# A change to a kernel

A Trainium2 kernel in raw Bass. Each change is traced through the code before it is run; then its result is given, and at the end why.

## The inputs

From the reference program:

~~~python
D_MODEL = 1024
BATCH = 1
SEQ = 1024
DEPTH = 1
DEC_BATCH = 1
DEC_SEQ = 32
PAST_LEN = 1024
CHUNK = 64
HA = 8
DKA = 128
DVA = 128
CONV_W = 4
QK_A = HA * DKA
VA = HA * DVA
C_CONV = 2 * QK_A + VA
HB = 8
DHB = 64
WB = HB * DHB
BAND_CHUNKS = 8
BAND_PAST = BAND_CHUNKS * CHUNK
REL_MIN = -(CHUNK - 1)
REL_MAX = 128
N_REL = REL_MAX - REL_MIN + 1
O_Z = C_CONV
O_B = O_Z + VA
O_A = O_B + HA
O_QKV_B = O_A + HA
O_GATE = O_QKV_B + 3 * WB
N_IN = O_GATE + 2 * D_MODEL
N_GROUPS = 4
EXP_PER_GROUP = 4
N_EXPERTS = N_GROUPS * EXP_PER_GROUP
D_EXPERT = 256
TOP_K = 2
ALPHA = (2 * DEPTH) ** 0.25
BETA_INIT = (8 * DEPTH) ** -0.25
LN_EPS = 1e-5
RMS_EPS = 1e-6
kernel_name = 'hybrid_streaming_encoder_step'
~~~

The reference program's inputs, by name, type and shape:

~~~text
x_prompt: float32 [1, 1024, 1024]
x_sample: float32 [1, 32, 1024]
c_prompt: float32 [1, 1024]
c_sample: float32 [1, 1024]
state_conv_a: float32 [1, 1, 3, 3072]
state_gdn: float32 [1, 1, 8, 128, 128]
cache_k_b: float32 [1, 1, 512, 8, 64]
cache_v_b: float32 [1, 1, 512, 8, 64]
ln_in_g: float32 [1024]
ln_in_b: float32 [1024]
w_mod: float32 [1, 1024, 6144]
b_mod: float32 [1, 6144]
w_in: float32 [1, 1024, 7696]
conv_w: float32 [1, 4, 3072]
a_log: float32 [1, 8]
dt_bias: float32 [1, 8]
gdn_norm_w: float32 [1, 128]
rel_bias: float32 [1, 8, 192]
w_up_a: float32 [1, 1024, 1024]
w_up_b: float32 [1, 512, 1024]
w_out: float32 [1, 1024, 1024]
ln1_g: float32 [1, 1024]
ln1_b: float32 [1, 1024]
w_rg: float32 [1, 1024, 4]
b_rg: float32 [1, 4]
w_re: float32 [1, 1024, 16]
b_re: float32 [1, 16]
w_gate_e: float32 [1, 16, 1024, 256]
w_up_e: float32 [1, 16, 1024, 256]
w_down_e: float32 [1, 16, 256, 1024]
ln2_g: float32 [1, 1024]
ln2_b: float32 [1, 1024]
~~~

## The kernel

This version passes the check below. Parts that the changes do not touch are left out, as marked.

~~~python
from contextlib import ExitStack
import numpy as np
import concourse.bass as bass
from concourse import mybir
F32 = mybir.dt.float32
F32R = mybir.dt.float32r
ALU = mybir.AluOpType
ACT = mybir.ActivationFunctionType
AX = mybir.AxisListType
P = 128
D = 1024
KD = D // P
PR = 1024
SR = 32
ROWS = PR + SR
TILES = PR // P + 1
PAD = TILES * P
# ... lines 18 to 20 left out
HA = 8
# ... lines 22 to 28 left out
DHB = 64
PAIRS = HB // 2
BAND = 512
# ... lines 32 to 35 left out
DE = 256
# ... lines 37 to 44 left out
RMS_EPS = 1e-6
L2_EPS = 1e-6
C_ID, C_CUM, C_ONE, C_NEG, C_M16, C_MOFF, C_CH0, C_CH1, C_BLK, C_VAL, C_SUM, C_IOTA = range(12)
NCONST = 12
V_ORDER, V_THR, V_CHUNK, V_PAIR = 16, 20, 32, 72
Q_G, Q_CUM, Q_NBETA, Q_BETA, Q_NBEG, Q_KD, Q_GL0, Q_GL1 = range(8)
# ... lines 51 to 53 left out
class Chain:
    def __init__(self, eng, sem, base=0):
        self.eng, self.sem, self.base, self.n = eng, sem, base, 0
    def mark(self, ins):
        ins.then_inc(self.sem, 1)
        self.n += 1
    def wait(self, n=None):
        self.eng.wait_ge(self.sem, self.base + (self.n if n is None else n))
    def link(self, ins):
        self.mark(ins)
        self.wait()
def flat2(ap):
    return ap.rearrange("p a b -> p (a b)")
class Core:
# ... lines 68 to 74 left out
    def sem(self, name):
# ... lines 76 to 101 left out
def phase_entry(nc, c):
# ... lines 103 to 111 left out
    with ExitStack() as ctx:
# ... lines 113 to 146 left out
        with nc.Block() as block:
# ... lines 148 to 251 left out
            def _(pe):
                def turn(t):
                    rows = rows_of(t)
# ... lines 255 to 330 left out
                for t in range(TILES):
                    rows = rows_of(t)
# ... lines 333 to 337 left out
            def _(dve):
# ... lines 339 to 379 left out
                def weights(w):
                    dve.wait_ge(g_high, w + 1)
                    hi, lo = c.w2[w]
                    dve.tensor_tensor(lo[:, :, :], c.wraw[:, :, :], plain(hi[:, :, :]), ALU.subtract).then_inc(g_split, 1)
                def low(k):
                    if k in BY_SCALAR:
                        dve.wait_ge(hi_done, BY_SCALAR.index(k) + 1)
                    else:
                        dve.wait_ge(hi_v, BY_VECTOR.index(k) + 1)
                    hi, lo = (m[:, k, :] for m in c.hT)
                    dve.tensor_tensor(lo, xT[:, k, :], plain(hi), ALU.subtract).then_inc(lo_done, 1)
# ... lines 391 to 433 left out
def phase_deltanet(nc, c):
    d = c.d
    G3 = 3
    LEAD_TAKE, EARLIER = 3, 16
    NGRP = TILES // G3
    W3 = G3 * P
    NCHUNK = TILES
    LAG = KD * NJ // 2
    HALF = 16
    BS = 2 * HALF
    RPB = P // BS
    QB, KB, VB, ZB = range(4)
    jobs = [(0, KB), (0, QB), (0, VB)]
    first_job = {}
    for h in range(-1, HA):
# ... lines 449 to 481 stand in the diff
    use, count = {}, [0] * NGRP
    for h in range(-1, HA):
        a = h + 1
        order = ([] if a == HA else ["KK", "SQ", "T_K"]) + \
# ... lines 486 to 492 left out
    with ExitStack() as ctx:
# ... lines 494 to 502 left out
        yat = buf("yat", [P, PAD])
        Dm, EG, ET, C, TT, kt, kd, PT, bv = (buf(n, [P, PAD]) for n in
                                             ("Dm", "EG", "ET", "C", "TT", "kt", "kd", "PT", "bv"))
        RT, R = (buf(n, [P, TILES * HB2]) for n in ("RT", "R"))
        HALVES = (slice(0, HB2), slice(HB2, P))
        qd, ks = buf("qd", [P, PAD]), buf("ks", [P, PAD])
        WZ = TILES * HB2
        NB, CR = C[:, 0:WZ], C[:, WZ:2 * WZ]
        Z1, Z2, XL = qd[:, 0:WZ], qd[:, WZ:2 * WZ], NB
        IV, sqq = bv[:, 0:WZ], kt
        blk = buf("blk", [P, BS, BS])
        blkT = buf("blkT", [P, TILES, BS])
        X = buf("X", [P, BS, BS])
# ... lines 516 to 521 left out
        obuf = buf("obuf", [P, TILES, P])
        S = [buf(f"S{i}", [P, P]) for i in range(2)]
        Ssam = buf("Ssam", [P, 2, P])
        u = buf("u", [P, 2, P])
        rest = buf("rest", [P, P])
# ... lines 527 to 529 left out
        col = buf("col", [P, 4, TILES])
        qe = buf("qe", [P, 2, TILES])
        ssq = buf("ssq", [P, 3, TILES])
        bank = [c.banks[:, i, :] for i in range(8)]
        pj, stg, ob, sw = (bank[0], bank[6]), bank[1:4], bank[4:6], bank[7]
        s = {n: c.sem("g_" + n) for n in (
# ... lines 536 to 542 stand in the diff
        def grp(m, g):
            return m[:, g * W3:(g + 1) * W3]
        def tl(m, t):
            return m[:, t * P:(t + 1) * P]
        def by_tile(m):
            return m[:, :].rearrange("p (t n) -> p t n", n=P)
        def hgrp(m, g):
            return m[:, g * G3 * HB2:(g + 1) * G3 * HB2]
        def hl(m, b, t):
            return m[HALVES[b], t * HB2:(t + 1) * HB2]
        def hby(m):
            return m[:, :].rearrange("p (t n) -> p t n", n=HB2)
        def grp3(m, g):
            return grp(m, g).rearrange("p (t n) -> p t n", n=P)
        def tok(h, q):
            return c.tok[:, h, q, :]
        def halves(ap):
            return ap.rearrange("p (t n) -> p t n", n=HB2)
        def take_from(eng, a, stage, g):
            eng.wait_ge(full[g], use[a, stage, g] + 1)
            return stg[g]
        def evacuated(eng, a, stage):
            for g in range(NGRP):
                eng.wait_ge(free[g], use[a, stage, g] + 1)
# ... lines 567 to 571 left out
        with nc.Block() as block:
            @block.sync
            def _(sp):
# ... lines 575 to 582 left out
                def rows(a):
# ... lines 584 to 620 left out
            def _(act):
# ... lines 622 to 653 left out
                def tap(a, b):
                    act.wait_ge(s["pj_taken"], 2 + NJ * (jobs.index((a, b)) + 1))
                    if a > 0:
                        last = "T_V" if b == VB else "QK"
                        act.wait_ge(full[NGRP - 1], use[a - 1, last, NGRP - 1] + 1)
                        if b == QB:
                            act.wait_ge(s["eq"], a)
                    act.activation(f[b][:, 0:CONVW], raw[b][:, 0:CONVW], ACT.Copy,
                                   scale=cw[:, a, b, 0:1]).then_inc(s["tap"], 1)
# ... lines 663 to 669 left out
                def prep(a):
# ... lines 671 to 676 left out
                    act.activation(Dm[:, :], Dm[:, :], ACT.Exp).then_inc(s["dm"], 1)
# ... lines 678 to 688 left out
                    yield
                    act.wait_ge(s["cols"], a + 1)
                    act.activation(col[:, 1, :], col[:, 0, :], ACT.Sqrt).then_inc(s["rk"], 1)
                    if a > 0:
# ... lines 693 to 699 stand in the diff
                    yield
                    act.wait_ge(s["x_done"], a + 1)
                    for r in range(RPB):
                        x = act.activation(hby(RT)[r * BS:(r + 1) * BS, :, r % 2 * BS:(r % 2 + 1) * BS],
                                           blkT[r * BS:(r + 1) * BS, :, :], ACT.Copy)
                    x.then_inc(s["rt"], 1)
# ... lines 706 to 709 left out
                def evacuate_upper(a, stage, dst):
                    up = HALVES[0]
                    for g in range(NGRP):
                        src = take_from(act, a, stage, g)
                        act.activation(dst(g), src[up, 0:G3 * HB2].rearrange("p (t n) -> p t n", n=HB2),
                                       ACT.Copy).then_inc(free[g], 1)
                for i in range(2):
                    take(i)
                act.wait_ge(s["init"], 2)
# ... lines 719 to 736 left out
                for h in range(-1, HA):
                    a, done = h + 1, 0
                    part = prep(a) if a < HA else iter(())
                    for n in range(SLOTS):
                        if h >= 0:
                            act.wait_ge(s["v"], NCHUNK * h + n + 1)
                            act.activation(u[:, n % 2, :], sw[:, 2 * P:3 * P], ACT.Copy).then_inc(s["u"], 1)
                        next(part, None)
                        if h >= 0:
                            r = rows_of(n)
# ... lines 747 to 753 stand in the diff
                            if i == 3 * NJ - 1:
                                tap(0, VB)
                        done = now
                    for _ in part:
# ... lines 758 to 768 stand in the diff
                                act.activation(ks[:, :], f[KB][:, :], ACT.Copy).then_inc(s["ks"], 1)
# ... lines 770 to 776 stand in the diff
                        for k in range(subs_done(h, done), subs_done(h, now)):
                            take(k)
                        done = now
            @block.gpsimd
            def _(pool):
                def low(w):
                    if w > NEXT:
                        return
                    pool.wait_ge(s["w_high"], w - EARLY + 1)
                    hi, lo = w2[w % 2]
                    pool.tensor_tensor(lo[:, :, :], wraw[:, :, :], plain(hi[:, :, :]), ALU.subtract).then_inc(s["w_split"], 1)
                def blocks(a):
                    pool.wait_ge(s["x_raw"], a + 1)
                    pool.memset(X[:, HALF:BS, 0:HALF], 0.0).then_inc(s["x_off"], 1)
                    pool.wait_ge(s["x_in"], 2 * (a + 1))
                    pool.memset(X[:, :, :].rearrange("p i j -> p (i j)")[:, 0:BS * BS:BS + 1], 1.0).then_inc(s["x_one"], 1)
                for m in (RT, R, TT):
                    pool.memset(m[:, :], 0.0)
                pool.memset(blk[:, :, :], 0.0).then_inc(s["init"], 1)
# ... lines 796 to 807 left out
            def _(pe):
# ... lines 809 to 824 left out
                def stage(a, name, mms, n=P):
                    for g in range(NGRP):
                        if use[a, name, g] > 0:
                            pe.wait_ge(free[g], use[a, name, g])
                        for t in range(G3 * g, G3 * g + G3):
                            mm = mms(t, stg[g][:, (t - G3 * g) * n:(t - G3 * g + 1) * n])
                        mm.then_inc(full[g], 1)
                def mul(lhsT, rhs):
                    return lambda t, out: pe.matmul(out, tl(lhsT, t), tl(rhs, t), start=True, stop=True)
                def corner(lhsT, rhs, out, b):
                    return pe.matmul(out[HALVES[b], 0:HB2], lhsT, rhs, start=True, stop=True)
# ... lines 836 to 840 left out
                    return both
                def inverses(t, out):
                    mul2(CR, Z2)(t, out)
# ... lines 844 to 850 stand in the diff
                    return lambda t, out: pe.transpose(out, tl(m, t), c.consts[:, C_ID, :])
                def norms(a):
                    pe.wait_ge(s["sq"], a + 1)
                    pe.wait_ge(free[1], use[a, "SQ", 1])
                    for t in range(TILES):
                        for rows in HALVES:
                            mm = pe.matmul(stg[1][rows, t:t + 1], tl(sqq, t)[:, rows], c.consts[:, C_ONE, 0:1], start=True, stop=True)
# ... lines 858 to 867 stand in the diff
                    norms(a)
                    yield
                    stage(a, "T_K", turn(f[KB]))
                    yield
                def second(h, a, name):
                    if name == "T_O":
                        if h >= 0:
                            pe.wait_ge(s["on"], h + 1)
# ... lines 876 to 880 left out
                    if name == "C":
                        pe.wait_ge(s["nt"], 2 * (a + 1))
                        pe.wait_ge(s["r"], a + 1)
                        stage(a, "C", mul2(NB, R), HB2)
                    if name == "Z1":
                        pe.wait_ge(s["rt"], a + 1)
                        stage(a, "Z1", mul2(CR, RT), HB2)
                    if name == "Z2":
                        stage(a, "Z2", mul2(CR, Z1), HB2)
# ... lines 890 to 896 stand in the diff
                    if name == "TX":
                        stage(a, "TX", upper, HB2)
                    if name == "QK":
                        stage(a, "QK", mul(f[KB], f[QB]))
                fill = products(range(1, len(jobs)))
                run(fill, 2 * KD)
                pe.wait_ge(s["init"], 2)
# ... lines 904 to 915 left out
                for h in range(-1, HA):
                    a = h + 1
                    part = prep(a) if a < HA else iter(())
                    for n in range(SLOTS):
                        fills = slot_steps(h, n)
                        if h < 0:
                            run(fill, sum(fills))
                            next(part, None)
# ... lines 924 to 930 stand in the diff
                            evacuated(pe, h, "QK")
                            pe.wait_ge(s["S"], NCHUNK * h)
                        else:
                            if n == 1:
                                pe.wait_ge(s["ks"], h + 1)
                                pe.wait_ge(s["eq"], h + 1)
# ... lines 937 to 941 left out
                            pe.wait_ge(s["S"], NCHUNK * h + n)
                            pe.matmul(sw[:, 0:P], tl(ks, n), Sn, start=True, stop=True).then_inc(s["z"], 1)
                            pe.wait_ge(s["o_taken"], NCHUNK * h + n + 1)
                            pe.matmul(out[:, 0:P], tl(qd, n), Sn, start=True, stop=False)
                            run(fill, fills[0])
                            pe.wait_ge(s["rest"], (NCHUNK - 1) * h + n)
                            pe.matmul(sw[:, 2 * P:3 * P], tl(TT, n), rest[:, :], start=True, stop=True).then_inc(s["v"], 1)
# ... lines 949 to 962 left out
            def _(dve):
                st = Chain(dve, s["chain"])
                def tap(a, b, k):
                    if k == 1:
                        dve.wait_ge(s["tap"], 3 * a + (KB, QB, VB).index(b) + 1)
                    else:
                        st.wait()
                    ins = dve.scalar_tensor_tensor(out=f[b][:, 0:CONVW], in0=raw[b][:, k:k + CONVW],
                                                   scalar=cw[:, a, b, k:k + 1], in1=f[b][:, 0:CONVW],
                                                   op0=ALU.mult, op1=ALU.add)
                    if k == CW - 1:
                        ins.then_inc(s[f"conv{b}"], 1)
                    else:
                        st.mark(ins)
                def eliminate(j):
                    n = HALF - 1 - j
                    part = X[:, 0, 0:1].ap[0]
                    def both(i, c, di, dc):
                        first = X[:, i, c:c + 1]
                        return bass.AP(first.tensor, first.offset, [part, [HALF * BS + HALF, 2], [di, n], [dc, j]])
                    m = both(j + 1, 0, BS, 1)
                    out = prod[:, :, 0:n * j].rearrange("p b (i c) -> p b i c", c=j)
                    st.link(dve.tensor_tensor(out, both(j + 1, j, BS, 0), both(j, 0, 0, 1), ALU.mult))
                    st.link(dve.tensor_tensor(m, m, out, ALU.add))
                def low(w):
                    dve.wait_ge(s["w_high"], w - EARLY + 1)
                    hi, lo = w2[w % 2]
                    dve.tensor_tensor(lo[:, :, :], wraw[:, :, :], plain(hi[:, :, :]), ALU.subtract).then_inc(s["w_split_v"], 1)
                def weighted_values(a, g):
                    src = take_from(dve, a, "T_V", g)
                    dve.tensor_tensor(grp3(bv, g), src[:, 0:W3].rearrange("p (t n) -> p t n", n=P),
                                      col[:, 3, G3 * g:G3 * g + G3].unsqueeze(2).to_broadcast([P, G3, P]),
                                      ALU.mult).then_inc(free[g], 1)
# ... lines 996 to 1007 stand in the diff
                        ins = dve.scalar_tensor_tensor(out=tl(Dm, t), in0=tl(Dm, t), scalar=c.tok[:, a, Q_CUM, t:t + 1],
# ... lines 1009 to 1025 stand in the diff
                        dve.wait_ge(s["rt"], a)
                    st.link(dve.tensor_tensor(blkT[:, :, :], blk[:, 0:TILES, :],
                                              c.consts[:, C_M16, HB2:HB2 + BS].unsqueeze(1).to_broadcast([P, TILES, BS]), ALU.mult))
                    st.link(dve.tensor_reduce(col[:, 0, :], blkT[:, :, :], AX.X, ALU.add))
# ... lines 1030 to 1032 left out
                    dve.tensor_tensor(nbeg[:, a % 2, :], tok(a, Q_NBEG), col[:, 0, :], ALU.mult).then_inc(s["cols"], 1)
                    yield
                    dve.transpose(X[:, :, :], blk[:, :, :].rearrange("p t i -> p i t")).then_inc(s["x_raw"], 1)
                    dve.wait_ge(s["cols"], a + 1)
                    st.mark(dve.transpose(c1c[:, :], c1[:, :]))
                    yield
                    dve.wait_ge(s["x_raw"], a + 1)
                    st.wait()
                    for b in range(2):
# ... lines 1042 to 1069 stand in the diff
                        dve.tensor_tensor(grp(dst, g), src[:, 0:W3], grp(other, g), op).then_inc(free[g], 1)
                def rows_scaled(a, g):
                    return c1[:, G3 * g:G3 * g + G3].unsqueeze(2).to_broadcast([P, G3, HB2])
                def plus_rt(a, stage, dst):
                    for g in range(NGRP):
# ... lines 1075 to 1153 stand in the diff
                    st.link(dve.tensor_scalar(y[:, 3, :, :], y[:, 1, :, :], 0.0, None, ALU.max))
                    dve.scalar_tensor_tensor(out=flat2(y[:, 2, :, :]), in0=flat2(y[:, 3, :, :]), scalar=2.0,
                                             in1=flat2(y[:, 1, :, :]), op0=ALU.mult, op1=ALU.subtract).then_inc(s["y_in"], 1)
                    dve.wait_ge(s["y_act"], 3)
# ... lines 1158 to 1179 left out
                    ins.then_inc(s["gcol"], 1)
                    st.mark(dve.tensor_tensor(tk[Q_NBEG], tk[Q_NBETA], y[:, 0, :, :], ALU.mult))
                    st.mark(dve.tensor_copy(tk[Q_KD], y[:, 1, :, :]))
                    st.mark(dve.tensor_copy(tk[Q_GL0], y[:, 2, :, :]))
# ... lines 1184 to 1197 stand in the diff
                    part = prep(a) if a < HA else iter(())
                    if h >= 0:
                        evacuated(dve, h, "T_V")
                    for n in range(SLOTS):
# ... lines 1202 to 1205 left out
                        if n == 0:
                            next(part, None)
                            dve.wait_ge(s["ds"], NCHUNK * h + 1)
                            dve.tensor_copy(S[1][:, :], sw[:, P:2 * P]).then_inc(s["S"], 1)
                            next(part, None)
                            continue
                        dve.wait_ge(s["z"], (NCHUNK - 1) * h + n)
                        dve.scalar_tensor_tensor(out=rest[:, :], in0=sw[:, 0:P], scalar=nbeg[:, h % 2, n:n + 1], in1=tl(bv, n),
                                                 op0=ALU.mult, op1=ALU.add).then_inc(s["rest"], 1)
# ... lines 1215 to 1217 left out
                        dve.wait_ge(s["ds"], NCHUNK * h + n + 1)
                        old, new = (S[n % 2][:, :], S[(n + 1) % 2][:, :]) if n < NCHUNK - 1 else (Ssam[:, 0, :], Ssam[:, 1, :])
                        dve.scalar_tensor_tensor(out=new, in0=old, scalar=c.tok[:, h, Q_GL0, n:n + 1], in1=sw[:, P:2 * P],
                                                 op0=ALU.mult, op1=ALU.add).then_inc(s["S"], 1)
                        next(part, None)
# ... lines 1223 to 1230 stand in the diff
    NKS = BAND + SR
    SCALE = float(DHB) ** -0.5
    ORDER = (2, 0, 1)
    FILL = 2
    with ExitStack() as ctx:
# ... lines 1236 to 1256 left out
        pj = ctx.enter_context(nc.psum_tensor("pja", [P, 512], F32))
# ... lines 1258 to 1288 left out
        with nc.Block() as block:
            @block.sync
            def _(sp):
# ... lines 1292 to 1308 left out
                def outputs(p):
# ... lines 1310 to 1315 left out
                    nt = (PR - BAND) // P
# ... lines 1317 to 1338 left out
                rows = d["b_mod"].rearrange("(m j c) -> j m c", m=3, j=4)
# ... lines 1340 to 1384 left out
            def _(act):
# ... lines 1386 to 1416 left out
                def soft(p, t, e):
# ... lines 1418 to 1421 left out
                    act.activation(pr[tile(p, t) % 2][e][:, 0:nk], x[e][:, 0:nk], ACT.Exp, scale=SCALE, bias=num[:, e, 1:2],
                                   accum_out=num[:, e, 2:3]).then_inc(s["p_ready"], 1)
# ... lines 1424 to 1479 left out
            def _(pe):
# ... lines 1481 to 1507 left out
                def scores(p, t):
# ... lines 1509 to 1518 left out
                    for a, b in cuts:
                        for e in range(2):
                            lo, hi = e * DHB, e * DHB + DHB
# ... lines 1522 to 1536 left out
                def values(p, t, vjobs):
# ... lines 1538 to 1616 left out
            def _(dve):
# ... lines 1618 to 1642 left out
                def centred(t):
                    r, rows = rows_of(t), xt[t % 2]
# ... lines 1645 to 1670 left out
                def low(p, o):
                    b = ORDER[o]
                    dve.wait_ge(s["w_high"], split(p, o))
                    if p > 1:
                        dve.wait_ge(s["pj_ready"], job(p - 1, o, NJ - 1))
                    dve.tensor_tensor(w2[b][1][:, :, :], w[b][:, :, :], plain(w2[b][0][:, :, :]),
                                      ALU.subtract).then_inc(s["w_split"], 1)
# ... lines 1678 to 1839 left out
                def low(j):
                    free(dve, j - 2)
                    hi, lo = w2[j % 2]
                    for h in range(2):
                        dve.wait_ge(w_high, 2 * (j - 2) + h + 1)
                        dve.tensor_tensor(lo[:, half(j, h), :], raw[j % 2][:, half(j, h), :], plain(hi[:, half(j, h), :]),
                                          ALU.subtract).then_inc(w_split, 1)
# ... lines 1847 to 1899 left out
        l1_in, r_in, y_ready, var_ready, std_ready, x1_ready, h2_ready, xT, ha, chain, rt, res, init, h_part, x_part = (
            c.sem("r_" + n) for n in ("l1", "rin", "y", "var", "std", "x1", "h2", "xT", "ha", "chain", "rt",
                                      "res", "init", "hpart", "xpart"))
# ... lines 1903 to 2159 left out
    low = buf("low", [P, 2, TILES], mybir.dt.int32)
# ... lines 2161 to 2164 left out
    share = buf("share", [P, 2, TILES])
# ... lines 2166 to 2169 left out
    chain, e_in, e_out, sel_ready, cnt_ready, small, spots, rows_T, cell, picked, hits, shares, ex_ready, ex_T = (
        c.sem("d_" + n) for n in ("chain", "ein", "eout", "sel", "cnt", "small", "spots", "rowsT", "cell", "picked",
                                  "hits", "shares", "ex", "exT"))
# ... lines 2173 to 2218 left out
        st = Chain(dve, chain)
        lg = c.lg
        def each(col, n=4):
# ... lines 2222 to 2242 left out
        st.link(dve.scalar_tensor_tensor(out=flat2(z[4][:, :, :]), in0=flat2(z[5][:, :, :]), scalar=-1e30,
                                         in1=flat2(z[3][:, :, :]), op0=ALU.mult, op1=ALU.add))
# ... lines 2245 to 2261 left out
        src = nch
# ... lines 2263 to 2308 left out
        st.link(dve.scalar_tensor_tensor(out=c.dest[:, :], in0=c.dest[:, :], scalar=spare[:, 0:1], in1=pso[:, 0:TCH],
                                         op0=ALU.mult, op1=ALU.add))
# ... lines 2311 to 2326 left out
        aT, ob = pair("aTx", [P, DE // P, P]), pair("ob", [P, D])
# ... lines 2328 to 2339 left out
        all_out, summed, neg_made, squared, var_ready, std_ready, norm, y_ready, y_out, chain, eps_set = (c.sem("f_" + n) for n in (
            "allout", "sum", "neg", "sq", "var", "std", "norm", "y", "yout", "chain", "eps"))
# ... lines 2342 to 2352 left out
        (w_high, w_low, xT, xTa, xTd, up, sgd, a, aTt, aTs, dn, od, experts_ready, init, gt_in, gt_made, picked, mixed, dest_ready) = (
            c.sem("e_" + n) for n in ("whigh", "wlow", "xT", "xTa", "xTd", "up", "sg", "a", "aT", "aTs", "dn", "od",
                                      "ready", "init", "gtin", "gtmade", "picked", "mixed", "dest"))
# ... lines 2356 to 2359 left out
        def walk(eng, split, turn, first, turn2, second, lead=lambda: None):
# ... lines 2361 to 2497 left out
                def second(n, b, k):
                    place = pe.value_load(c.table[0:1, bass.ds(n + TAB_S, 1)], min_val=0, max_val=RING - 1)
                    pe.wait_ge(aTs, n + 2)
                    pe.wait_ge(od, n + 1)
                    for h in range(2):
                        for i in range(DE // P):
                            mm = pe.matmul(psD[:, h * 512:(h + 1) * 512], aT[b][:, i, :],
                                           c.wdn[:, bass.ds(place, 1), i, h * 512:(h + 1) * 512].rearrange("p a c -> p (a c)"),
                                           start=(i == 0), stop=(i == DE // P - 1))
                    mm.then_inc(dn, 1)
# ... lines 2508 to 2578 left out
                def index(n, b):
                    dve.wait_ge(xT, n + 1)
                    dve.tensor_copy(idx[b][:, :], c.rows[:, bass.ds(n, 1)]).then_inc(idx_ready, 1)
# ... lines 2582 to 2606 left out
                def second(n, b, k):
                    dve.wait_ge(od, n + 1)
                    dve.tensor_copy(wcol[:, 0:1], c.weights[:, bass.ds(n, 1)]).then_inc(picked, 1)
                    dve.tensor_copy(wcol[:, 1:2], c.second[:, bass.ds(n, 1)]).then_inc(picked, 1)
                    dve.wait_ge(picked, 2 * n + 2)
                    dve.scalar_tensor_tensor(out=mix[:, :], in0=gt[:, 1, :], scalar=wcol[:, 1:2], in1=gt[:, 0, :],
                                             op0=ALU.mult, op1=ALU.add).then_inc(mixed, 1)
                    dve.wait_ge(mixed, n + 1)
                    dve.wait_ge(dn, n + 3)
                    dve.wait_ge(o_out[b], 16 * k + 16)
                    dve.tensor_copy(sidx[b][:, :], c.dest[:, bass.ds(n, 1)]).then_inc(dest_ready, 1)
                    dve.scalar_tensor_tensor(out=ob[b][:, :], in0=psD[:, :], scalar=wcol[:, 0:1], in1=mix[:, :],
                                             op0=ALU.mult, op1=ALU.mult).then_inc(od, 1)
# ... lines 2620 to 2646 left out
    r, col = np.arange(P)[:, None], np.arange(P)[None, :]
# ... lines 2648 to 2714 left out
        c.consts = sb(nc, ctx, "consts", [P, NCONST, P])
# ... lines 2716 to 2719 left out
        c.rows, c.weights, c.second, c.dest = (sb(nc, ctx, n, [P, TCH]) for n in (
            "slot_row_cols", "slot_weights", "slot_second", "slot_dest"))
# ... lines 2722 to 2730 left out
                c.tok = sb(nc, part, "tok", [P, HA, NQ, TILES])
# ... lines 2732 to 2734 left out
                    c.banks = first.enter_context(nc.psum_tensor("banks", [P, 8, 512], F32))
# ... lines 2736 to 2784 left out
~~~

## The check

Each version is built for the chip and then run in the instruction-level simulator with its race detector on. The run must end, and the outputs must be finite and agree with the reference within bounds. A version can fail by a data race, a semaphore race, a deadlock, NaN or inf, wrong values, a read of memory that it has not written, or a refusal by the build. The simulator fills memory that was never written with NaN and refuses most reads of bytes that still belong to an earlier tile. The race detector takes semaphore waits and drains, with what follows from them, as order. Queue order serves between TensorE's matmuls and transposes, except in the row-tile case below; on another engine it does not order a compute instruction's write after an earlier compute instruction's read, whatever the distance. It also counts as data races, when nothing orders them, two engines on one PSUM bank and 32-partition quadrant, reads included; two matmuls from different row tiles of one tiling mode into one bank and quadrant; and two Pool instructions in which different Q7 cores both read or both write the same 16 partitions, the cores being counted from each operand's start partition. A wait on an engine's compute instruction covers its earlier compute instructions. Most reads of SBUF or PSUM bytes last written under another tensor's name are refused, padding included.

## Change 1, to the kernel above

~~~diff
--- before.py
+++ after.py
@@ -449,33 +449,32 @@
         first_job[h] = len(jobs)
         jobs += [(h, ZB)] if h >= 0 else []
         jobs += [(h + 2, b) for b in (KB, QB, VB) if h + 2 < HA]
-        jobs += [(HA, b) for b in ((KB,) if h == HA - 2 else (QB, VB) if h == HA - 1 else ())]
+        jobs += [(HA, b) for b in ((KB, QB) if h == HA - 2 else (VB,) if h == HA - 1 else ())]
     first_job[HA] = len(jobs)
     NSUB = NJ * len(jobs)
     NEXT = len(jobs)
     c.ahead = NEXT % 2
     EARLY = 2
-    in_slots = [first_job[h] + 1 for h in range(-1, HA - 1)]
-    after_stage = {"QK": 2, "ZI": 3}
-    by_vector = sorted(in_slots + [first_job[h] + n for h in range(-1, HA - 1) for n in after_stage.values()
-                                   if first_job[h] + n < first_job[h + 1] + (n == 2)])
+    by_vector = [w for h in range(-1, HA - 1) for w in range(first_job[h] + 1, first_job[h + 1])]
     by_pool = [w for w in range(EARLY, NEXT + 1) if w not in by_vector]
     SLOTS = NCHUNK
-    A2 = ("QK", "C", "Z1", "Z2", "ZI", "X", "T_O", "T_V", "TX")
-    SHARE = {"QK": 5, "C": 5, "Z1": 5, "Z2": 5, "ZI": 5, "T_O": 4, "X": 5, "T_V": 4, "TX": 5}
+    A2 = ("QK", "C", "Z1", "Z2", "ZI", "X", "T_O", "TX", "T_V")
+    SHARE = {"QK": 4, "X": 6, "T_O": 4, "TX": 4, "T_V": 6}
+    LAST_SHARE = {"QK": 5, "X": 4, "T_O": 2, "T_V": 1}
     HB2 = P // 2
     def start(h):
         return KD * NJ * first_job[h] - (LAG if 0 <= h < HA - 1 else EARLIER if h < 0 else 0)
     def slot_steps(h, n):
-        per = 6 if h < 0 else 4 if h == HA - 2 else 6
+        per = 4 if h == HA - 1 else 6 if h in (-1, HA - 2) else 8
         total = start(h + 1) - start(h)
         lo, hi = min(per * n, total), min(per * (n + 1), total)
-        return (hi - lo + 2) // 3, (hi - lo + 1) // 3, (hi - lo) // 3
+        return (hi - lo + 2) // 3, (hi - lo) // 3, (hi - lo + 1) // 3
     def after_slots(h):
         return sum(sum(slot_steps(h, n)) for n in range(SLOTS))
     def stage_steps(h, i):
         left = start(h + 1) - start(h) - after_slots(h)
-        upto = [sum(SHARE[name] for name in A2[:n]) for n in (i, i + 1, len(A2))]
+        share = SHARE if h < HA - 1 else LAST_SHARE
+        upto = [sum(share.get(name, 0) for name in A2[:n]) for n in (i, i + 1, len(A2))]
         return left * upto[1] // upto[2] - left * upto[0] // upto[2]
     def subs_done(h, done):
         return (start(h) + done) // KD
@@ -536,7 +535,7 @@
             "small", "init", "w_raw", "w_high", "w_split", "w_split_v", "pj_ready", "pj_taken", "conv0", "conv1", "conv2", "tap",
             "actv", "sq", "rows_in", "eg_in", "dm_min", "dm", "cols", "rk", "blk_in", "x_raw", "x_off", "x_in",
             "x_one", "x_done", "rt", "r", "kd", "ks", "eq", "st_in", "S_out", "y_out", "tail_out",
-            "z", "rest", "v", "u", "ds", "S", "o", "o_taken", "ms", "rms", "on", "chain",
+            "z", "rest", "v", "u", "ds", "S", "o", "o_taken", "o_sq", "ms", "rms", "on", "chain",
             "nt", "y_in", "y_act", "g_made", "cum", "e_in", "e_done", "gcol", "growT", "grow", "grow_out")}
         full = [c.sem(f"g_full{g}") for g in range(NGRP)]
         free = [c.sem(f"g_free{g}") for g in range(NGRP)]
@@ -693,7 +692,6 @@
                         tap(a, VB)
                     yield
                     yield
-                    yield
                     for g in range(NGRP):
                         src = take_from(act, a, "T_K", g)
                         act.activation(grp(kt, g), src[:, 0:W3], ACT.Copy).then_inc(free[g], 1)
@@ -747,7 +745,11 @@
                             if n == 0 and h > 0:
                                 act.wait_ge(full[NGRP - 1], use[h - 1, "T_O", NGRP - 1] + 1)
                             act.wait_ge(s["o"], NCHUNK * h + n + 1)
-                            act.activation(obuf[0:r, n, :], ob[(NCHUNK * h + n) % 2][0:r, 0:P], ACT.Copy).then_inc(s["o_taken"], 1)
+                            out = ob[(NCHUNK * h + n) % 2]
+                            act.activation(obuf[0:r, n, :], out[0:r, 0:P], ACT.Copy)
+                            if n == 0:
+                                act.wait_ge(s["ms"], h)
+                            act.activation(out[0:r, P:2 * P], out[0:r, 0:P], ACT.Square, accum_out=ssq[0:r, 0, n:n + 1]).then_inc(s["o_taken"], 1)
                         now = done + sum(slot_steps(h, n))
                         for i in range(subs_done(h, done), subs_done(h, now)):
                             take(i)
@@ -758,11 +760,11 @@
                         pass
                     for i, stage in enumerate(A2):
                         if a < HA:
-                            if stage == "X":
+                            if stage == "QK":
                                 silu(a, VB)
                             if stage == "TX":
                                 evacuate_upper(a, "TX", lambda g: grp3(TT, g)[HALVES[0], :, HB2:P])
-                            if stage == "C":
+                            if stage == "X":
                                 act.wait_ge(s["actv"], 3 * a + 1)
                                 if a > 0:
                                     act.wait_ge(s["ds"], NCHUNK * a)
@@ -770,7 +772,7 @@
                             if stage == "T_V" and a + 1 < HA:
                                 act.wait_ge(s["ks"], a + 1)
                                 tap(a + 1, KB)
-                        if h >= 0 and stage == "ZI":
+                        if h >= 0 and stage == "C":
                             act.wait_ge(s["ms"], h + 1)
                             act.activation(ssq[:, 2, :], ssq[:, 1, :], ACT.Sqrt).then_inc(s["rms"], 1)
                         now = done + stage_steps(h, i)
@@ -844,7 +846,7 @@
                     return corner(hl(Z2, 0, t), hl(CR, 0, t), out[:, HB2:P], 0)
                 def cross(t, out):
                     up, low = HALVES
-                    return corner(tl(ET, t)[up, low], hl(IV, 0, t), out, 1)
+                    return corner(tl(ET, t)[up, low], hl(IV, 0, t), out[:, HB2:P], 1)
                 def upper(t, out):
                     return corner(hl(XL, 1, t), tl(TT, t)[HALVES[1], HALVES[1]], out, 0)
                 def turn(m):
@@ -858,10 +860,9 @@
                     mm.then_inc(full[1], 1)
                 def prep(a):
                     yield
+                    yield
                     pe.wait_ge(s["actv"], 3 * a + 1)
                     stage(a, "KK", mul(f[KB], f[KB]))
-                    yield
-                    yield
                     yield
                     yield
                     yield
@@ -890,7 +891,7 @@
                     if name == "ZI":
                         stage(a, "ZI", inverses)
                     if name == "X":
-                        stage(a, "X", cross, HB2)
+                        stage(a, "X", cross)
                     if name == "T_V":
                         pe.wait_ge(s["actv"], 3 * a + 3)
                         stage(a, "T_V", turn(f[VB]))
@@ -924,7 +925,7 @@
                             continue
                         out = ob[(NCHUNK * h + n) % 2]
                         if n == 0:
-                            evacuated(pe, h, "TX")
+                            evacuated(pe, h, "T_V")
                             pe.matmul(sw[:, 2 * P:3 * P], tl(TT, 0), tl(bv, 0), start=True, stop=True).then_inc(s["v"], 1)
                             run(fill, fills[0] + fills[1])
                             pe.wait_ge(s["kd"], h + 1)
@@ -996,12 +997,9 @@
                 def prep(a):
                     if a > 0:
                         tap(a, KB, 1)
-                    yield
-                    if a > 0:
                         tap(a, KB, 2)
+                    yield
                     tap(a, KB, 3)
-                    yield
-                    tap(a, QB, 1)
                     yield
                     dve.wait_ge(s["rows_in"], 16 * (a + 1))
                     for t in range(TILES):
@@ -1009,17 +1007,23 @@
                                                        in1=c.consts[:, C_NEG, :], op0=ALU.subtract, op1=ALU.min)
                     ins.then_inc(s["dm_min"], 1)
                     yield
+                    tap(a, QB, 1)
+                    yield
                     tap(a, QB, 2)
+                    tap(a, QB, 3)
+                    yield
+                    low(first_job[a - 1] + 1)
                     yield
                     dve.wait_ge(s["dm"], a + 1)
                     for g in range(NGRP):
                         src = take_from(dve, a, "KK", g)
                         dve.tensor_tensor(grp(ET, g), src[:, 0:W3], grp(Dm, g), ALU.mult).then_inc(free[g], 1)
                     yield
-                    tap(a, QB, 3)
-                    yield
-                    if first_job[a - 1] + 1 in in_slots:
-                        low(first_job[a - 1] + 1)
+                    evacuated(dve, a, "KK")
+                    for rows in HALVES:
+                        dve.tensor_tensor(hby(NB)[rows, :, :], by_tile(ET)[rows, :, rows],
+                                          c.consts[rows, C_MOFF, rows].unsqueeze(1).to_broadcast([HB2, TILES, HB2]),
+                                          ALU.mult).then_inc(s["nt"], 1)
                     yield
                     dve.wait_ge(s["blk_in"], a + 1)
                     if a > 0:
@@ -1042,28 +1046,34 @@
                         m = X[:, b * HALF:(b + 1) * HALF, b * HALF:(b + 1) * HALF]
                         dve.tensor_tensor(m, m, c1c[:, b * HALF:(b + 1) * HALF].unsqueeze(2).to_broadcast([P, HALF, HALF]),
                                           ALU.mult).then_inc(s["x_in"], 1)
-                    yield
-                    evacuated(dve, a, "KK")
-                    for rows in HALVES:
-                        dve.tensor_tensor(hby(NB)[rows, :, :], by_tile(ET)[rows, :, rows],
-                                          c.consts[rows, C_MOFF, rows].unsqueeze(1).to_broadcast([HB2, TILES, HB2]),
-                                          ALU.mult).then_inc(s["nt"], 1)
-                    yield
                     dve.wait_ge(s["x_in"], 2 * (a + 1))
                     dve.wait_ge(s["x_one"], a + 1)
-                    for j in range(1, HALF - 1):
+                    for j in range(1, 5):
                         eliminate(j)
-                        if j == 8:
-                            src = take_from(dve, a, "SQ", 1)
-                            dve.tensor_scalar(qe[:, a % 2, :], src[:, 0:TILES], float(P * RMS_EPS), float(P * RMS_EPS * L2_EPS),
-                                              ALU.mult, ALU.add).then_inc(free[1], 1)
-                        if j in (4, 7, 10):
-                            yield
-                    yield
+                    yield
+                    for j in range(5, 8):
+                        eliminate(j)
+                    yield
+                    for j in range(8, 12):
+                        eliminate(j)
+                    src = take_from(dve, a, "SQ", 1)
+                    dve.tensor_scalar(qe[:, a % 2, :], src[:, 0:TILES], float(P * RMS_EPS), float(P * RMS_EPS * L2_EPS),
+                                      ALU.mult, ALU.add).then_inc(free[1], 1)
+                    yield
+                    if first_job[a - 1] + 2 < first_job[a]:
+                        low(first_job[a - 1] + 2)
+                    yield
+                    for j in range(12, HALF - 1):
+                        eliminate(j)
                     dve.wait_ge(s["x_off"], a + 1)
                     st.link(dve.transpose(blk[:, :, :].rearrange("p t c -> p c t"), X[:, :, :].rearrange("p i c -> p c i")))
                     dve.transpose(blkT[:, :, :].rearrange("p t i -> p (t i)"),
                                   blk[:, 0:TILES, :].rearrange("p t c -> p (t c)")).then_inc(s["x_done"], 1)
+                    yield
+                    tap(a, VB, 1)
+                    yield
+                    tap(a, VB, 2)
+                    tap(a, VB, 3)
                 def combine(a, stage, dst, other, op):
                     for g in range(NGRP):
                         src = take_from(dve, a, stage, g)
@@ -1075,79 +1085,69 @@
                         src = take_from(dve, a, stage, g)
                         dve.tensor_tensor(dst(g), src[:, 0:G3 * HB2], hgrp(RT, g), ALU.add).then_inc(free[g], 1)
                 def second(h, a, name):
-                    if a < HA:
-                        up, low_ = HALVES
-                        if name == "C":
-                            for g in range(NGRP):
-                                src = halves(take_from(dve, a, "C", g)[:, 0:G3 * HB2])
-                                dve.tensor_tensor(halves(hgrp(CR, g)), src, rows_scaled(a, g), ALU.mult).then_inc(free[g], 1)
-                        if name == "Z1":
-                            dve.wait_ge(s["rt"], a + 1)
-                            plus_rt(a, "Z1", lambda g: hgrp(Z1, g))
-                        if name == "Z2":
-                            plus_rt(a, "Z2", lambda g: hgrp(Z2, g))
-                        if name == "ZI":
-                            dve.wait_ge(s["r"], a + 1)
-                            for g in range(NGRP):
-                                src = take_from(dve, a, "ZI", g)[:, 0:W3].rearrange("p (t n) -> p t n", n=P)
-                                rt, r = halves(hgrp(RT, g)), halves(hgrp(R, g))
-                                dve.tensor_tensor(halves(hgrp(IV, g))[up, :, :], src[up, :, HB2:P], r[up, :, :], ALU.add)
-                                dve.tensor_tensor(grp3(TT, g)[up, :, up], src[up, :, 0:HB2], rt[up, :, :], ALU.add)
-                                dve.tensor_tensor(grp3(TT, g)[low_, :, low_], src[low_, :, 0:HB2], rt[low_, :, :],
-                                                  ALU.add).then_inc(free[g], 1)
-                        if name == "X":
-                            for g in range(NGRP):
-                                src = halves(take_from(dve, a, "X", g)[:, 0:G3 * HB2])
-                                dve.tensor_tensor(halves(hgrp(XL, g))[low_, :, :], src[low_, :, :], rows_scaled(a, g)[low_, :, :],
-                                                  ALU.mult).then_inc(free[g], 1)
-                        if name == "T_V":
-                            dve.wait_ge(s["rk"], a + 1)
-                            st.link(dve.tensor_tensor(col[:, 3, :], tok(a, Q_BETA), col[:, 1, :], ALU.mult))
-                            for g in range(NGRP):
-                                weighted_values(a, g)
-                        if name == "QK":
-                            combine(a, "QK", PT, Dm, ALU.mult)
-                        if name == "X":
-                            evacuated(dve, a, "T_K")
-                            if a > 0:
-                                dve.wait_ge(s["ds"], NCHUNK * a)
-                            dve.tensor_tensor(by_tile(kd), by_tile(kt), tok(a, Q_KD).unsqueeze(2).to_broadcast([P, TILES, P]),
-                                              ALU.mult).then_inc(s["kd"], 1)
-                        if name == "TX":
-                            dve.wait_ge(full[NGRP - 1], use[a, "TX", NGRP - 1] + 1)
-                            dve.wait_ge(s["actv"], 3 * a + 2)
-                            dve.wait_ge(s["eg_in"], 16 * (a + 1))
-                            dve.tensor_tensor(by_tile(qd), by_tile(f[QB]), by_tile(EG), ALU.mult).then_inc(s["eq"], 1)
-                    if h >= 0:
-                        output(h, name)
-                    if a < HA and name in V_TAPS:
-                        tap(a, VB, 1 + V_TAPS.index(name))
-                V_TAPS = ("QK", "C", "Z2")
+                    up, low_ = HALVES
+                    if name == "QK":
+                        combine(a, "QK", PT, Dm, ALU.mult)
+                    if name == "C":
+                        for g in range(NGRP):
+                            src = halves(take_from(dve, a, "C", g)[:, 0:G3 * HB2])
+                            dve.tensor_tensor(halves(hgrp(CR, g)), src, rows_scaled(a, g), ALU.mult).then_inc(free[g], 1)
+                    if name == "Z1":
+                        dve.wait_ge(s["rt"], a + 1)
+                        plus_rt(a, "Z1", lambda g: hgrp(Z1, g))
+                    if name == "Z2":
+                        plus_rt(a, "Z2", lambda g: hgrp(Z2, g))
+                    if name == "ZI":
+                        dve.wait_ge(s["r"], a + 1)
+                        srcs = []
+                        for g in range(NGRP):
+                            src = take_from(dve, a, "ZI", g)[:, 0:W3].rearrange("p (t n) -> p t n", n=P)
+                            srcs.append(src)
+                            dve.tensor_tensor(halves(hgrp(IV, g))[up, :, :], src[up, :, HB2:P], halves(hgrp(R, g))[up, :, :],
+                                              ALU.add).then_inc(free[g], 1)
+                        for g, src in enumerate(srcs):
+                            rt = halves(hgrp(RT, g))
+                            dve.tensor_tensor(grp3(TT, g)[up, :, up], src[up, :, 0:HB2], rt[up, :, :], ALU.add)
+                            dve.tensor_tensor(grp3(TT, g)[low_, :, low_], src[low_, :, 0:HB2], rt[low_, :, :], ALU.add)
+                    if name == "X":
+                        for g in range(NGRP):
+                            src = take_from(dve, a, "X", g)[:, 0:W3].rearrange("p (t n) -> p t n", n=P)
+                            dve.tensor_tensor(halves(hgrp(XL, g))[low_, :, :], src[low_, :, HB2:P], rows_scaled(a, g)[low_, :, :],
+                                              ALU.mult).then_inc(free[g], 1)
+                    if name == "T_V":
+                        dve.wait_ge(s["rk"], a + 1)
+                        st.link(dve.tensor_tensor(col[:, 3, :], tok(a, Q_BETA), col[:, 1, :], ALU.mult))
+                        for g in range(NGRP):
+                            weighted_values(a, g)
+                def scaled_keys(a):
+                    evacuated(dve, a, "T_K")
+                    if a > 0:
+                        dve.wait_ge(s["ds"], NCHUNK * a)
+                    dve.tensor_tensor(by_tile(kd), by_tile(kt), tok(a, Q_KD).unsqueeze(2).to_broadcast([P, TILES, P]),
+                                      ALU.mult).then_inc(s["kd"], 1)
+                def scaled_queries(a):
+                    dve.wait_ge(s["actv"], 3 * a + 2)
+                    dve.wait_ge(s["eg_in"], 16 * (a + 1))
+                    dve.tensor_tensor(by_tile(qd), by_tile(f[QB]), by_tile(EG), ALU.mult).then_inc(s["eq"], 1)
                 def output(h, name):
-                    if name == "Z1":
+                    if name == "QK":
                         dve.wait_ge(s["o_taken"], NCHUNK * (h + 1) + 2)
-                        if h > 0:
-                            dve.wait_ge(s["y_out"], 16 * h)
-                        st.link(dve.tensor_tensor(by_tile(yat), obuf[:, :, :], obuf[:, :, :], ALU.mult))
-                    if name == "Z2":
-                        st.link(dve.tensor_reduce(ssq[:, 0, :], by_tile(yat), AX.X, ALU.add))
                         st.link(dve.scalar_tensor_tensor(out=ssq[:, 1, :], in0=ssq[:, 0, :], scalar=1.0 / P,
                                                          in1=qe[:, h % 2, :], op0=ALU.mult, op1=ALU.add))
                         dve.reciprocal(ssq[:, 1, :], ssq[:, 1, :]).then_inc(s["ms"], 1)
-                    if name == "ZI":
+                    if name == "X":
                         dve.wait_ge(s["rms"], h + 1)
                         dve.tensor_tensor(obuf[:, :, :], obuf[:, :, :],
                                           ssq[:, 2, :].unsqueeze(2).to_broadcast([P, TILES, P]), ALU.mult).then_inc(s["on"], 1)
                     if name == "T_O":
+                        if h > 0:
+                            dve.wait_ge(s["y_out"], 16 * h)
                         dve.wait_ge(s["pj_taken"], 2 + NJ * (jobs.index((h, ZB)) + 1))
                         for g in range(NGRP):
                             src = take_from(dve, h, "T_O", g)
                             lo, hi = g * W3, min((g + 1) * W3, ROWS)
                             dve.scalar_tensor_tensor(out=yat[:, lo:hi], in0=src[:, 0:hi - lo], scalar=nw[:, 0:1],
                                                      in1=zs[:, lo:hi], op0=ALU.mult, op1=ALU.mult).then_inc(free[g], 1)
-                def stage_low(h, name):
-                    if h < HA - 1 and name in after_stage and first_job[h] + after_stage[name] in by_vector:
-                        low(first_job[h] + after_stage[name])
                 def decays():
                     st.link(dve.tensor_tensor(y[:, 1, :, :], c.ba[:, :, HA:2 * HA],
                                               c.adt[:, 1, :].unsqueeze(1).to_broadcast([P, TILES, HA]), ALU.add))
@@ -1184,14 +1184,15 @@
                     st.link(dve.tensor_copy(tk[Q_GL1], y[:, 3, :, :]))
                     dve.wait_ge(s["growT"], 1)
                     dve.tensor_copy(grow, stg[1][0:NT, 0:2 * P].rearrange("p (q n) -> p q n", q=2)).then_inc(s["grow"], 1)
+                st.mark(dve.memset(ssq[:, 0, :], 0.0))
                 for i, sem in enumerate((s["pj_taken"], s["o_taken"])):
-                    dve.memset(ssq[:, 0, i:i + 1], 0.0).then_inc(sem, 2)
+                    dve.memset(ssq[:, 1, i:i + 1], 0.0).then_inc(sem, 2)
                 for b in range(3):
                     st.mark(dve.memset(raw[b][:, 0:CW - 1], 0.0))
                     st.mark(dve.memset(f[b][:, ROWS:PAD], 0.0))
                 st.mark(dve.memset(obuf[:, :, :], 0.0))
                 st.link(dve.memset(c1[:, :], 0.0))
-                dve.memset(ssq[:, 0, 2:3], 0.0).then_inc(s["init"], 1)
+                dve.memset(ssq[:, 1, 2:3], 0.0).then_inc(s["init"], 1)
                 decays()
                 for h in range(-1, HA):
                     a = h + 1
@@ -1223,8 +1224,16 @@
                     for _ in part:
                         pass
                     for name in A2:
-                        second(h, a, name)
-                        stage_low(h, name)
+                        if a < HA:
+                            second(h, a, name)
+                        if h >= 0:
+                            output(h, name)
+                        if a < HA and name == "QK" and first_job[h] + 3 < first_job[a]:
+                            low(first_job[h] + 3)
+                        if a < HA and name == "X":
+                            scaled_keys(a)
+                        if a < HA and name == "T_O":
+                            scaled_queries(a)
 def phase_attention(nc, c):
     d = c.d
     W = KT * P
~~~

### Trace

1. Hunks in order.
- Job table: `(HA, QB)` moves one head earlier; `by_vector` is now every weight from `first_job[h] + 1` to `first_job[h + 1] - 1`. `A2` ends in TX, T_V; shares and slot splits change.
- `o_sq` joins the semaphore names; no printed line uses it.
- ACT prep loses one `yield`. ACT slots: `Square` of `out` into `out[0:r, P:2 * P]` (PSUM) with `accum_out` into `ssq[:, 0, n]`; `o_taken` moves to it.
- ACT stages: silu VB moves to QK, the `actv`/`ds` waits with `ks` move to X, the `rms` Sqrt moves to C.
- PE: `cross` writes columns HB2:P; X uses pitch 128; KK is one yield later; slot 0 is gated on T_V.
- DVE prep: taps, KK, `nt`, eliminations, weight splits and V taps are reordered.
- DVE `second`: ZI is split into an IV loop and a TT loop; X reads columns HB2:P; `scaled_keys` and `scaled_queries` become helpers; `output` is restaged; `ssq` memsets change.

2. Weight splits. `first_job[-1]` is 3. The h = -1 round adds three jobs for head 1, so `first_job[0]` = 6 and `by_vector` holds 4 and 5. DVE calls `low(4)` and `low(5)` in prep, and `3 + 3 < 6` is false, so there is no third call. For h = 0, one ZB and three jobs give `first_job[1]` = 10 and weights 7, 8, 9, with three calls. For h = 6 there are ZB, (8, KB), (8, QB): three jobs, two weights, two calls. Each is in rising order, and no listed weight is left without a call.

3. The ACT Square. Does it collide with the PE on the `ob` bank? PE writes that bank after `pe.wait_ge(s["o_taken"], NCHUNK * h + n + 1)`, now raised by Square, which comes after Copy on the same queue, and a wait on it covers Copy. The output is fp32 in PSUM, legal for ScalarE.
`ssq[:, 0, n]` of head h overwrites what DVE read for head h-1; `act.wait_ge(s["ms"], h)` at n = 0 orders this, since `ms` is raised by the reciprocal after that read. Rows 32 to 127 of column 8 come from `dve.memset(ssq[:, 0, :], 0.0)`, so no unwritten bytes are read. DVE's read follows `o_taken >= 9 * (h + 1) + 2`; the memset of two supplies the offset 2.

4. `yat`. The square no longer passes through it, and the wait on `y_out >= 16 * h` moved to T_O, in front of its only printed write. `ssq[:, 1, :]` is rewritten for the next head after an `o_taken` wait that comes later on ACT than the Sqrt reading it. These moves keep their waits.

5. `nt` moved earlier: `NB` shares its bytes with `XL`, which TX of the previous head reads on PE. DVE has by then passed `take_from(dve, a, "T_V", g)` for that head, and T_V follows TX in `A2`, so the matmul reads are behind the `full` wait. `ET` is read after `evacuated(dve, a, "KK")`, whose `free` counts DVE itself raised. That closes.

6. The ZI split, the changed release. Per group g:
`dve.tensor_tensor(halves(hgrp(IV, g))[up, :, :], src[up, :, HB2:P], ..., ALU.add).then_inc(free[g], 1)`
Then, after all three groups, the second loop reads `src[up, :, 0:HB2]` and `src[low_, :, 0:HB2]` from the same banks `stg[g]` = bank 1 + g. Nothing increments after these reads. In the old code the `free[g]` increment sat on the last of the three reads.
Does anything else keep the PE out of bank 1 + g until the second loop is over? DVE order: IV0 (free[0]), IV1 (free[1]), IV2 (free[2]), TT-up0, TT-low0, TT-up1, TT-low1, TT-up2, TT-low2.
PE side: `stage(a, "X", cross)` waits only `pe.wait_ge(free[g], use[a, name, g])`. ZI is the use just before X in that group, so for g = 0 the wait is met when IV0 completes, with TT-up0 and TT-low0 still ahead on DVE.

7. What does the PE then touch? `cross` is `corner(tl(ET, t)[up, low], hl(IV, 0, t), out[:, HB2:P], 1)`, and `corner` writes `out[HALVES[1], 0:HB2]`: partitions 64 to 127, columns 64 to 127 of each tile's 128 columns. For t = 0 this is bank 1, quadrants 2 and 3, columns 64:128. TT-low0 reads bank 1, partitions 64 to 127, columns 0:64 of each tile.
The columns are disjoint, so no value is overwritten; the move to HB2:P accounts for that. But the Trainium skill's PSUM page says a collision is by bank and 32-partition quadrant, disjoint columns included, and that the guard must be by bank × quadrant. Quadrants 2 and 3 of bank 1 are shared.
TT-up0 reads quadrants 0 and 1, which `cross` does not write; that pair is safe. TT-low is not.

8. Middle and last groups: g = 1 is released by IV1, with TT-low1 five instructions later; g = 2 by IV2, with TT-low2 six later. All three groups have the pair, in every head from a = 0 to 7.
Could a different wait order it? The X branch of PE `second` has no wait of its own. The projection steps between stages wait on weights; DVE's splits in `A2` come after QK, before ZI, and the next are in the following head's prep. `free[g]` is raised for X only by XL's op, after the TT loop, but that gates T_O or TX, not X itself. A wait on IV's increment covers earlier DVE instructions, not later ones. In the reverse direction, TT-low waits on no `full` of X, as its `take_from` was for ZI. So the accesses are unordered both ways.

9. Is TT itself safe for TX? `upper` reads TT's lower block and `XL`; TX's `free` wait is met by XL or a later DVE read, which is after the TT loop in order. That closes. `cross` reads only ET and IV, and IV is covered by `free[g]`.

10. Remaining moves. `scaled_keys` keeps its T_K and `ds` waits. `scaled_queries` writes `qd` (over Z1, Z2) after taking X, so PE is past ZI, their last reader. `bv` (over IV) is written after `full` of T_V, past `cross`. The prep yields pair with unprinted slot lines (lines 937 to 941, 1202 to 1205), so a stall there cannot be excluded, but none shows.

11. Weighing: the ZI release ahead of the TT reads leaves PE writes and DVE reads of banks 1 to 3, quadrants 2 and 3, with no order, on every head and first met at a = 0. Values would probably stay right, so the expected report is a PSUM bank conflict from the race detector. A deadlock through the reordered prep is a distant second. The forecast is a data race.

Verdict before the run: it fails with a data race (chance of passing: 6 in 100).

### Result

The version failed with a data race.

~~~text
PsumBankConflict: PSUM bank conflict (core 0): DVE READ(banks) and the earlier PE WRITE(banks) both use PSUM bank 1, partitions 64-95, and nothing orders them: the earlier instruction is PE instruction #627 and engine DVE is only synchronized with PE instructions through #624.
Prior Instruction I-2747 :  PE Matmult out=[dt.float32@banks_set+262976:[[4096, 64], [1, 64]]] in=[dt.float32@bv_set+128:[[1152, 64], [1, 64]], dt.float32@ET_set+320:[[1152, 64], [1, 64]]] start_tensor_calc=True stop_tensor_calc=True tile_size=(64, 64) tile_position=(0, 64)  update:S[g_full0]++1
Current Instruction I-7426 : DVE TensorTensor out=[dt.float32@TT_set+73792:[[1152, 64], [128, 3], [1, 64]]] in=[dt.float32@banks_set+262656:[[4096, 64], [128, 3], [1, 64]], dt.float32@RT_set+36864:[[576, 64], [1, 192]]] op=AluOpType.add 
~~~

## Trying a fix

Steps 6 to 8 found it: PE #627 is `cross` for tile 2 (bank 1, column 320), and the DVE read at bank 1, column 0, partitions 64-95, is TT-low0. The low read must precede `free[g]`; the upper read may stay behind, since `cross` writes only quadrants 2 and 3.

~~~diff
--- before.py
+++ after.py
@@ -1104,4 +1104,6 @@
                             src = take_from(dve, a, "ZI", g)[:, 0:W3].rearrange("p (t n) -> p t n", n=P)
                             srcs.append(src)
+                            dve.tensor_tensor(grp3(TT, g)[low_, :, low_], src[low_, :, 0:HB2], halves(hgrp(RT, g))[low_, :, :],
+                                              ALU.add)
                             dve.tensor_tensor(halves(hgrp(IV, g))[up, :, :], src[up, :, HB2:P], halves(hgrp(R, g))[up, :, :],
                                               ALU.add).then_inc(free[g], 1)
@@ -1109,5 +1111,4 @@
                             rt = halves(hgrp(RT, g))
                             dve.tensor_tensor(grp3(TT, g)[up, :, up], src[up, :, 0:HB2], rt[up, :, :], ALU.add)
-                            dve.tensor_tensor(grp3(TT, g)[low_, :, low_], src[low_, :, 0:HB2], rt[low_, :, :], ALU.add)
                     if name == "X":
                         for g in range(NGRP):
~~~

Each group's `free[g]` now also covers the TT-low read, the only ZI read left in quadrants 2 and 3. TT-up still runs after the release but shares no quadrant with `cross`, and the XL increment covers it before the bank's next use. No count changes. The remaining risk is a second fault hidden behind this one, in the reordered prep whose slot lines are partly left out; nothing printed shows one, so a pass is the likelier outcome. Chance of passing: 80 in 100.

The patched version passed the check.

The run confirms that, with the low read ahead of `free[g]`, the check finds no fault in the rest of the change either; the patched version was not run on a chip. The patch cures the fault. It gives up part of the early release: X now also waits for each group's TT-low add, while the TT-up adds stay behind the release. No run tested any other hunk alone.

## Why change 1 failed

The rule that decides the case is the check's, and that of the Trainium skill's PSUM page: two engines are ordered by bank × quadrant, whatever the columns. Before the change, the increment of `free[g]` sat on the third read of each group, so PE's wait for it covered every ZI read of the bank.

A chip would be harmed if the two accesses overlap: by that page the collision raises an error, and colliding reads mostly return wrong data.

The trace in hindsight. Steps 6 and 7 decided it: the release ahead of the reads, then the shared quadrants despite disjoint columns. Step 8's distances hold. The message does not print the head, so "first met at a = 0" in step 11 is likely only.

Step 10 left the reordered yields open because slot lines are not printed. The patched version keeps those yields and passes, which settles that doubt, and likewise the deadlock ranked second in step 11. Whether the values of the failing version would have stayed right was not shown.

To carry over. When a PSUM release is moved onto an earlier read, list every later access to that bank on the releasing engine and compare its 32-partition quadrants, not its columns, with what the matmuls let in by the release write. A shared quadrant needs the access before the release, or another wait that orders the two.
